# Two-step deferred attention in the first chunk, hung on later projection strips, and a new schedule for the last local blocks and the output projection

A Trainium2 kernel in Tile, reviewed for correctness before it was run.

## The reference

~~~python
import jax, jax.numpy as jnp
from jax import lax
import numpy as np
D_MODEL = 2048
BATCH = 1
SEQ = 1024
DEPTH = 1
DEC_BATCH = 1
DEC_SEQ = 256
PAST_LEN = 128
HEAD_DIM = 128
N_HEADS_A = 8
N_KV_A = 2
N_HEADS_B = 8
D_A = N_HEADS_A * HEAD_DIM
D_KV_A = N_KV_A * HEAD_DIM
D_B = N_HEADS_B * HEAD_DIM
D_MIX = D_A + D_B
D_IN = D_A + 2 * D_KV_A + D_A + 4 * D_B
N_META = 16
GRID_W = 64
WIN_R_MAX = 8
WIN_C = 16
Q_BLOCK = 128
ROPE_THETA = 10000.0
EPS = 1e-6
kernel_name = "hymba_gqa_natten_encoder"
def rms_norm(x, w):
    xf = x.astype(jnp.float32)
    y = xf * lax.rsqrt(jnp.mean(xf * xf, axis=-1, keepdims=True) + EPS)
    return (y * w.astype(jnp.float32)).astype(x.dtype)
def split_points():
    sizes = [D_A, D_KV_A, D_KV_A, D_A, D_B, D_B, D_B, D_B]
    pts, acc = [], 0
    for s in sizes[:-1]:
        acc += s
        pts.append(acc)
    return pts
def axial_rope_tables(n_tok):
    t = jnp.arange(n_tok, dtype=jnp.int32)
    row = jnp.concatenate([jnp.full((N_META,), -1, jnp.int32), t // GRID_W]).astype(jnp.float32)
    col = jnp.concatenate([jnp.arange(N_META, dtype=jnp.int32), t % GRID_W]).astype(jnp.float32)
    half = HEAD_DIM // 2
    inv_freq = ROPE_THETA ** (-jnp.arange(0, half, 2, dtype=jnp.float32) / half)
    ang_r = row[:, None] * inv_freq[None, :]
    ang_c = col[:, None] * inv_freq[None, :]
    return (jnp.cos(ang_r), jnp.sin(ang_r), jnp.cos(ang_c), jnp.sin(ang_c))
def _rotate(x, cos, sin):
    x1, x2 = jnp.split(x, 2, axis=-1)
    c = cos[None, :, None, :]
    s = sin[None, :, None, :]
    return jnp.concatenate([x1 * c - x2 * s, x1 * s + x2 * c], axis=-1)
def apply_axial_rope(x, tabs):
    cr, sr, cc, sc = tabs
    xr, xc = jnp.split(x.astype(jnp.float32), 2, axis=-1)
    return jnp.concatenate([_rotate(xr, cr, sr), _rotate(xc, cc, sc)], axis=-1).astype(x.dtype)
def global_gqa(q, k, v):
    B, N = q.shape[0], q.shape[1]
    G = N_HEADS_A // N_KV_A
    scale = HEAD_DIM ** -0.5
    def attend(qb):
        L = qb.shape[1]
        qg = qb.reshape(B, L, N_KV_A, G, HEAD_DIM)
        s = jnp.einsum('blkgd,bskd->bkgls', qg, k).astype(jnp.float32) * scale
        p = jax.nn.softmax(s, axis=-1).astype(v.dtype)
        o = jnp.einsum('bkgls,bskd->blkgd', p, v)
        return o.reshape(B, L, D_A)
    o_meta = attend(q[:, :N_META])
    S = N - N_META
    nb = S // Q_BLOCK
    q_blocks = q[:, N_META:].reshape(B, nb, Q_BLOCK, N_HEADS_A, HEAD_DIM).transpose(1, 0, 2, 3, 4)
    o_real = lax.map(attend, q_blocks)
    o_real = o_real.transpose(1, 0, 2, 3).reshape(B, S, D_A)
    return jnp.concatenate([o_meta, o_real], axis=1)
def neighbourhood_tables(n_tok):
    rows = n_tok // GRID_W
    kr = min(WIN_R_MAX, rows)
    t = jnp.arange(n_tok, dtype=jnp.int32)
    r = t // GRID_W
    c = t % GRID_W
    r0 = jnp.clip(r - kr // 2, 0, rows - kr)
    c0 = jnp.clip(c - WIN_C // 2, 0, GRID_W - WIN_C)
    kr_idx = r0[:, None] + jnp.arange(kr, dtype=jnp.int32)[None, :]
    kc_idx = c0[:, None] + jnp.arange(WIN_C, dtype=jnp.int32)[None, :]
    key_idx = (kr_idx[:, :, None] * GRID_W + kc_idx[:, None, :]).reshape(n_tok, kr * WIN_C)
    off_r = kr_idx - r[:, None] + (WIN_R_MAX - 1)
    off_c = kc_idx - c[:, None] + (WIN_C - 1)
    bias_idx = (off_r[:, :, None] * (2 * WIN_C - 1) + off_c[:, None, :]).reshape(n_tok, kr * WIN_C)
    return key_idx, bias_idx
def neighbourhood_attention(q, k, v, rpb):
    B, N, H, Dh = q.shape
    S = N - N_META
    key_idx, bias_idx = neighbourhood_tables(S)
    W = key_idx.shape[1]
    rpb_flat = rpb.reshape(H, -1).astype(jnp.float32)
    scale = Dh ** -0.5
    qm, km, vm = q[:, :N_META], k[:, :N_META], v[:, :N_META]
    kx, vx = k[:, N_META:], v[:, N_META:]
    sm = jnp.einsum('bqhd,bkhd->bhqk', qm, km).astype(jnp.float32) * scale
    o_meta = jnp.einsum('bhqk,bkhd->bqhd', jax.nn.softmax(sm, axis=-1).astype(v.dtype), vm)
    def attend(args):
        qb, kidx, bidx = args
        kg = kx[:, kidx]
        vg = vx[:, kidx]
        s_win = jnp.einsum('bqhd,bqwhd->bhqw', qb, kg).astype(jnp.float32) * scale + rpb_flat[:, bidx][None]
        s_meta = jnp.einsum('bqhd,bkhd->bhqk', qb, km).astype(jnp.float32) * scale
        p = jax.nn.softmax(jnp.concatenate([s_meta, s_win], axis=-1), axis=-1).astype(v.dtype)
        return (jnp.einsum('bhqk,bkhd->bqhd', p[..., :N_META], vm)
                + jnp.einsum('bhqw,bqwhd->bqhd', p[..., N_META:], vg))
    nb = S // Q_BLOCK
    q_blocks = q[:, N_META:].reshape(B, nb, Q_BLOCK, H, Dh).transpose(1, 0, 2, 3, 4)
    o_real = lax.map(attend, (q_blocks, key_idx.reshape(nb, Q_BLOCK, W), bias_idx.reshape(nb, Q_BLOCK, W)))
    o_real = o_real.transpose(1, 0, 2, 3, 4).reshape(B, S, H * Dh)
    return jnp.concatenate([o_meta.reshape(B, N_META, H * Dh), o_real], axis=1)
def encoder_layer(h, norm_w, w_in, q_norm_a, k_norm_a, q_norm_b, k_norm_b, rpb, w_out, rope_tabs):
    B, N, _ = h.shape
    u = rms_norm(h, norm_w) @ w_in.astype(h.dtype)
    qa, ka, va, za, qb, kb, vb, zb = jnp.split(u, split_points(), axis=-1)
    qa = apply_axial_rope(rms_norm(qa.reshape(B, N, N_HEADS_A, HEAD_DIM), q_norm_a), rope_tabs)
    ka = apply_axial_rope(rms_norm(ka.reshape(B, N, N_KV_A, HEAD_DIM), k_norm_a), rope_tabs)
    va = va.reshape(B, N, N_KV_A, HEAD_DIM)
    ya = global_gqa(qa, ka, va) * jax.nn.silu(za)
    qb = rms_norm(qb.reshape(B, N, N_HEADS_B, HEAD_DIM), q_norm_b)
    kb = rms_norm(kb.reshape(B, N, N_HEADS_B, HEAD_DIM), k_norm_b)
    vb = vb.reshape(B, N, N_HEADS_B, HEAD_DIM)
    yb = neighbourhood_attention(qb, kb, vb, rpb) * jax.nn.silu(zb)
    y = jnp.concatenate([ya, yb], axis=-1) @ w_out.astype(h.dtype)
    return h + y
def setup_inputs(seed: int = 0) -> dict:
    key = jax.random.key(seed)
    ks = jax.random.split(key, 12)
    f32 = jnp.float32
    return {
        "x_prompt": jax.random.normal(ks[0], (BATCH, SEQ, D_MODEL), f32),
        "x_sample": jax.random.normal(ks[1], (DEC_BATCH, DEC_SEQ, D_MODEL), f32),
        "meta_tokens": jax.random.normal(ks[2], (N_META, D_MODEL), f32),
        "norm_w": 1.0 + 0.02 * jax.random.normal(ks[3], (DEPTH, D_MODEL), f32),
        "w_in": jax.random.normal(ks[4], (DEPTH, D_MODEL, D_IN), f32) * D_MODEL ** -0.5,
        "q_norm_a": 1.0 + 0.02 * jax.random.normal(ks[5], (DEPTH, HEAD_DIM), f32),
        "k_norm_a": 1.0 + 0.02 * jax.random.normal(ks[6], (DEPTH, HEAD_DIM), f32),
        "q_norm_b": 1.0 + 0.02 * jax.random.normal(ks[7], (DEPTH, HEAD_DIM), f32),
        "k_norm_b": 1.0 + 0.02 * jax.random.normal(ks[8], (DEPTH, HEAD_DIM), f32),
        "rpb": 0.1 * jax.random.normal(ks[9], (DEPTH, N_HEADS_B, 2 * WIN_R_MAX - 1, 2 * WIN_C - 1), f32),
        "w_out": jax.random.normal(ks[10], (DEPTH, D_MIX, D_MODEL), f32) * D_MIX ** -0.5,
    }
def reference(x_prompt, x_sample, meta_tokens, norm_w, w_in, q_norm_a, k_norm_a, q_norm_b, k_norm_b, rpb, w_out):
    def encode(x):
        B, S, _ = x.shape
        meta = jnp.broadcast_to(meta_tokens.astype(x.dtype)[None], (B, N_META, D_MODEL))
        h = jnp.concatenate([meta, x], axis=1)
        tabs = axial_rope_tables(S)
        for l in range(DEPTH):
            h = encoder_layer(h, norm_w[l], w_in[l], q_norm_a[l], k_norm_a[l],
                              q_norm_b[l], k_norm_b[l], rpb[l], w_out[l], tabs)
        return h[:, N_META:]
    y_prompt = encode(x_prompt)
    y_sample = encode(x_sample)
    return (y_prompt, y_sample)
_drawn_inputs = setup_inputs
def setup_inputs(seed=0):
    import zlib
    import numpy as np
    out = dict(_drawn_inputs(seed))
    spreads = {}
    factors = {'norm_w': 8.0,
     'q_norm_a': 8.0,
     'k_norm_a': 8.0,
     'q_norm_b': 8.0,
     'k_norm_b': 8.0,
     'rpb': 8.0}
    for name, (base, spread) in spreads.items():
        noise = np.random.default_rng([zlib.crc32(name.encode()), seed]).standard_normal(out[name].shape)
        drawn = base * np.exp(spread * noise) if base else spread * noise
        out[name] = __import__('jax').numpy.asarray(drawn.astype(out[name].dtype))
    for name, factor in factors.items():
        out[name] = (out[name] * factor).astype(out[name].dtype)
    return out
~~~

## The kernel before

This version passed the check below.

Parts that the change does not touch are left out, as marked.

~~~python
from contextlib import ExitStack
import numpy as np
import concourse.bacc as bacc
import concourse.bass as bass
import concourse.bass_isa as bass_isa
import concourse.tile as tile
from concourse import mybir
from concourse.bass_utils import run_bass_kernel_spmd
from concourse.masks import make_identity
F32 = mybir.dt.float32
F32R = mybir.dt.float32r
BF16 = mybir.dt.bfloat16
AF = mybir.ActivationFunctionType
ALU = mybir.AluOpType
RED = bass_isa.ReduceOp
PSUM = bass.MemoryType.PSUM
DRAM = bass.MemoryType.DRAM
P = 128
DM = 2048
KT = 16
NMETA = 16
M3 = 3 * NMETA
ML = 4 * NMETA
NS = 256
NP = 1024
# ... lines 26 to 28 left out
NB = 512
NT2 = 272
NX = 560
ALIGN = 128
NH = 8
EPS = 1e-6
SCALE = 128 ** -0.5
NEG = -1e30
QB = 256
WIN0 = (0, 1, 3, 4)
HALF = 192
WARM = 9
WTYPE = (0, 1, 1, 2)
FILL = 1
WCH = 4
LAG = 6
TH = (NP + NS) // 2
NT = TH // P
FB = 512
FH = DM // 2
QA, KA, VA, ZA, QB_, KB, VB, ZB = 0, 8, 10, 12, 20, 28, 36, 44
AGAIN = {KA, VA, ZA} | {a + h for a in (QB_, KB, VB, ZB) for h in range(4, 8)}
class Kern:
    def __init__(self, tc, io):
        self.tc, self.nc, self.io = tc, tc.nc, io
    def split(self, hi, lo, full):
        nc = self.nc
        self.hi = nc.scalar.copy(hi, full).ins
        return nc.vector.tensor_tensor(out=lo, in0=full, in1=hi.bitcast(F32), op=ALU.subtract).ins
    def rsqrt(self, ms, n):
        nc = self.nc
        l = self.ev.tile([P, n], F32, tag="ev", name="rs_l")
        nc.scalar.activation(l[:], ms, AF.Ln)
        r0 = self.ev.tile([P, n], F32, tag="ev", name="rs_r0")
# ... lines 63 to 65 left out
        nc.vector.scalar_tensor_tensor(out=r0[:], in0=l[:], scalar=1.5, in1=r0[:], op0=ALU.subtract, op1=ALU.mult)
        return r0
    def start_chunk(self, T):
        self.xs, self.xraw = {}, {}
        self.scale = self.rb, self.eb = [self.one.tile([P, T], F32, tag=n, name=n) for n in ("rb", "eb")]
    def load_x(self, kt):
        if kt < KT and kt not in self.xraw:
            r = self.xr.tile([P, T1], F32, tag="xr", name="xr")
            self.nc.sync.dma_start(r[:], self.io["x1"][:, kt, :])
            self.xraw[kt] = r[:]
    def square(self, kt):
        nc, r = self.nc, self.xraw[kt]
        if kt == 0:
            nc.scalar.activation(self.rb[:], r, AF.Square, scale=DM ** -0.5)
# ... lines 80 to 82 left out
    def get_x(self, kt):
        nc = self.nc
        if kt not in self.xs:
            for i in range(kt, kt + 3):
                self.load_x(i)
            r = self.xraw[kt]
            t = self.x.tile([P, 2, T1], F32R, tag="x", name="x", align_bytes=ALIGN)
            h, l = t[:, 0, :], t[:, 1, :]
# ... lines 91 to 104 left out
    def load_x2(self, kt):
# ... lines 106 to 108 left out
        for i in range(2):
            r = self.xr.tile([P, T1], F32, tag="xr", name="xq")
# ... lines 111 to 125 left out
    def load_all_x(self):
        nc = self.nc
        for kt in range(KT):
            w = self.nw[:, kt:kt + 1]
            self.xs[kt] = []
            ta = self.x.tile([P, 2, NB], F32R, tag="xa", name="x", align_bytes=ALIGN)
            tb = self.xb.tile([P, NX], F32R, tag="xb", name="xb", align_bytes=ALIGN)
# ... lines 133 to 152 left out
    def strips(self, jobs, getx):
        nc, tc = self.nc, self.tc
        out = [[pool.tile([P, 512], F32, tag=tag, name="pp") for pool, tag in pools] for _, _, pools in jobs]
        for c in range(KT // WCH):
            ws = []
            for j, (s, _, _) in enumerate(jobs):
                wp = self.w if j < 2 else self.w1
                with tc.high_priority(offset=self.woff):
                    w = self.raw.tile([P, WCH, P], F32, tag="raw", name="wr")
# ... lines 162 to 164 left out
                    wh = wp.tile([P, WCH, P], F32R, tag="wh", name="wh")
                    wl = wp.tile([P, WCH, P], F32R, tag="wl", name="wl")
                    if self.second and s not in AGAIN:
                        nc.sync.dma_start(wl[:].bitcast(F32), self.wld[s][:, c * WCH:(c + 1) * WCH, :])
                        nc.scalar.copy(wh[:], w[:])
                    else:
                        for i, e in cuts:
                            self.lastsplit = self.split(wh[:, i:e], wl[:, i:e], w[:, i:e])
                            self.lasthi = self.hi
                ws.append((wh, wl))
                if not self.second and s not in AGAIN:
                    nc.sync.dma_start(self.wld[s][:, c * WCH:(c + 1) * WCH, :], wl[:].bitcast(F32))
            for b in range(len(jobs[0][1])):
                for k in range(WCH):
                    kt = c * WCH + k
                    xh, xl = getx(kt)[b]
                    first, last = kt == 0, kt == KT - 1
                    for (wh, wl), ps, (_, blocks, _) in zip(ws, out, jobs):
                        p, n = ps[b], blocks[b][1]
                        nc.tensor.matmul(p[:, :n], wh[:, k, :], xh[:, :n], start=first, stop=False)
                        nc.tensor.matmul(p[:, :n], wh[:, k, :], xl[:, :n], start=False, stop=False)
                        nc.tensor.matmul(p[:, :n], wl[:, k, :], xh[:, :n], start=False, stop=last)
        return out
    def qk_evac(self, ps, o, n, wc, rope, segs, full=None):
        nc = self.nc
        ms = self.ev.tile([P, n], F32, tag="ev", name="ms")
        nc.scalar.activation(ms[:], ps[:, :n], AF.Square, scale=P ** -0.5)
        m2 = self.ev.tile([P, n], F32, tag="ev", name="m2")
        nc.gpsimd.partition_all_reduce(m2[:], ms[:], P, RED.add)
        nc.vector.tensor_tensor(out=m2[:], in0=m2[:], in1=self.eb[:, o:o + n], op=ALU.add)
        if rope is not None:
            t = self.ev.tile([P, n], F32, tag="ev", name="t")
            nc.scalar.activation(t[:], ps[:, :n], AF.Copy, scale=wc)
            ts = self.ev.tile([P, n], F32, tag="ev", name="ts")
# ... lines 199 to 215 left out
    def v_rows(self, ps, o, n):
        vt = self.ev.tile([P, n], F32, tag="ev", name="vt")
        self.nc.vector.tensor_tensor(out=vt[:], in0=ps[:, :n], in1=self.rb[:, o:o + n], op=ALU.mult)
        return vt
    def v_turn(self, vt, offs, m=P):
        tp = self.tp.tile([P, 4, P], F32, tag="tp", name="tp")
# ... lines 222 to 224 left out
    def z_evac(self, ps, o, n, segs):
        nc = self.nc
        z = self.ev.tile([P, n], F32, tag="ev", name="z")
        nc.vector.tensor_tensor(out=z[:], in0=ps[:, :n], in1=self.rb[:, o:o + n], op=ALU.mult)
        a = self.ev.tile([P, n], F32, tag="ev", name="za")
# ... lines 230 to 236 left out
    def meta_scores(self, pm, meta, qh, ql, scale):
# ... lines 238 to 240 left out
        sm, sl = (self.sm.tile([M3, QB], F32, tag=n, name=n) for n in ("Sm", "Sl"))
# ... lines 242 to 244 left out
    def all_max(self, m1, sm):
        nc = self.nc
        nc.vector.tensor_tensor(out=m1[:NMETA], in0=m1[:NMETA], in1=sm[:NMETA], op=ALU.max)
        ma = self.t.tile([P, QB], F32, tag="t", name="ma")
# ... lines 249 to 259 left out
    def all_sum(self, a1, sm):
        nc = self.nc
        nc.vector.tensor_tensor(out=a1[:NMETA], in0=a1[:NMETA], in1=sm[:NMETA], op=ALU.add)
        tot = self.t.tile([P, QB], F32, tag="t", name="tot")
        nc.gpsimd.partition_all_reduce(tot[:], a1[:], P, RED.add)
        return tot
    def put_y(self, po, tot, zs, ydst):
        nc = self.nc
        r = self.t.tile([P, QB], F32, tag="t", name="r")
# ... lines 269 to 272 left out
        y = self.y.tile([P, QB], F32, tag="y", name="y")
# ... lines 274 to 280 left out
    def attend(self, q, zs, keys, meta, vals, vmeta, ydst):
# ... lines 282 to 284 left out
        S = []
        mx = None
        for p in range(nt // 2):
            ps = self.sp.tile([P, 2, QB], F32, tag="sp", name="sp")
# ... lines 289 to 293 left out
            s = self.s.tile([P, 2, QB], F32, tag="S", name="S")
            nc.scalar.copy(s[:], ps[:])
            S.append(s)
            if p == 1:
                mx = self.mx.tile([P, 2, QB], F32, tag="mx", name="mx")
# ... lines 299 to 301 left out
        pm = self.sp.tile([P, 2, QB], F32, tag="sp", name="sm_ps")
        sm = self.meta_scores(pm[:, 0, :], meta, qh, ql, 1.0)
        src = S[0] if mx is None else mx
        m1 = self.t.tile([P, QB], F32, tag="t", name="m1")
        nc.vector.tensor_tensor(out=m1[:], in0=src[:, 0, :], in1=src[:, 1, :], op=ALU.max)
        ma = self.all_max(m1, sm)
        mb = ma[:].unsqueeze(1).to_broadcast([P, 2, QB])
        for p in range(nt // 2):
# ... lines 310 to 312 left out
            if p == 1:
                acc = self.mx.tile([P, 2, QB], F32, tag="mx", name="acc")
# ... lines 315 to 317 left out
        pm3 = self.meta_probs(sm, ma, SCALE)
        src = S[0] if nt == 2 else acc
        a1 = self.t.tile([P, QB], F32, tag="t", name="a1")
        nc.vector.tensor_tensor(out=a1[:], in0=src[:, 0, :], in1=src[:, 1, :], op=ALU.add)
        tot = self.all_sum(a1, sm)
        po = self.op.tile([P, QB], F32, tag="po", name="po")
        for j in range(nt):
            p, i = divmod(j, 2)
            if i == 0:
                ph = self.ph.tile([P, 2, QB], F32R, tag="ph", name="ph", align_bytes=ALIGN)
                pl = self.ph.tile([P, 2, QB], F32R, tag="pl", name="pl", align_bytes=ALIGN)
                self.split(ph[:], pl[:], S[p][:])
            vh, vl = vals[j]
            nc.tensor.matmul(po[:], vh, ph[:, i, :], start=j == 0, stop=False)
            nc.tensor.matmul(po[:], vl, ph[:, i, :], start=False, stop=False)
            nc.tensor.matmul(po[:], vh, pl[:, i, :], start=False, stop=False)
        nc.tensor.matmul(po[:], vmeta, pm3[:], start=False, stop=True)
        self.put_y(po, tot, zs, ydst)
    def attend_sample(self, q, zs, k, km, vals, vmeta, tab, ydst):
        nc = self.nc
        ps = self.sp.tile([P, 2, QB], F32, tag="sp", name="sp")
        ps = ps[:].rearrange("p a b -> p (a b)")
        for i in range(2):
            nc.tensor.matmul(ps[:, HALF * i:HALF * i + HALF], k[:, P * i:P * i + P], q[:, 64 * i:64 * i + HALF], start=True, stop=True)
        pm = self.sp.tile([P, 2, QB], F32, tag="sp", name="sm_ps")
        nc.tensor.matmul(pm[:M3, 0, :], km, q, start=True, stop=True)
        sm = self.sm.tile([M3, QB], F32, tag="Sm", name="Sm")
        nc.scalar.activation(sm[:], pm[:M3, 0, :], AF.Copy, scale=SCALE)
        s = self.s.tile([P, 2, QB], F32, tag="S", name="S")
        s = s[:].rearrange("p a b -> p (a b)")
        w = 2 * HALF
        nc.vector.scalar_tensor_tensor(out=s[:, :w], in0=ps[:, :w], scalar=SCALE, in1=tab, op0=ALU.mult, op1=ALU.add)
        def ap(t, off, dims):
            return bass.AP(t.tensor, t.offset + off, [list(t.ap[0])] + dims)
        def gather(name, op):
            m = self.t.tile([P, QB], F32, tag="t", name=name)
            nc.vector.tensor_copy(ap(m[:], 0, [[192, 2], [1, 64]]), ap(s, 0, [[320, 2], [1, 64]]))
            nc.vector.tensor_tensor(out=m[:, 64:192], in0=s[:, 64:192], in1=s[:, 192:320], op=op)
            return m
        ma = self.all_max(gather("m1", ALU.max), sm)
        v = ap(s, 0, [[HALF, 2], [1, HALF]])
        nc.vector.tensor_tensor(out=v, in0=v, in1=ap(ma[:], 0, [[64, 2], [1, HALF]]), op=ALU.subtract)
        nc.scalar.activation(s[:, :w], s[:, :w], AF.Exp)
        pm3 = self.meta_probs(sm, ma, 1.0)
        tot = self.all_sum(gather("a1", ALU.add), sm)
        po = self.op.tile([P, QB], F32, tag="po", name="po")
        nc.tensor.matmul(po[:], vmeta, pm3[:], start=True, stop=False)
        for i in range(2):
            nc.tensor.matmul(po[:, 64 * i:64 * i + HALF], vals[:, i, :], s[:, HALF * i:HALF * i + HALF], start=False, stop=i == 1)
        self.put_y(po, tot, zs, ydst)
    def attend_strip(self, q, qf, zs, k, meta, vals, vmeta, tab, w, ydst):
        nc = self.nc
# ... lines 370 to 372 left out
        pa = self.sp.tile([P, 2, QB], F32, tag="sp", name="sp")
        pb = self.sp.tile([P, 2, QB], F32, tag="sp", name="sp")
        sa = self.s.tile([P, 2, QB], F32, tag="S", name="S")
        sb = self.s.tile([P, 2, QB], F32, tag="S", name="S")
# ... lines 377 to 392 left out
        def gather(name, op):
            m = self.t.tile([P, QB], F32, tag="t", name=name)
# ... lines 395 to 407 left out
        po = self.op.tile([P, QB], F32, tag="po", name="po")
# ... lines 409 to 413 left out
    def bias_table(self, h, name, shape):
        tab = self.tab.tile([P, *shape], F32, tag="bt", name=name)
# ... lines 416 to 418 left out
    def rows_out(self, vt, n, dst, o):
        nc = self.nc
        for a in range(0, n, 4 * P):
            offs = range(a, min(n, a + 4 * P), P)
            full = [x for x in offs if x + P <= n]
            t = self.ev.tile([P, 4, P], F32, tag="ev", name="vl")
            tp = self.tp.tile([P, 4, P], F32, tag="tp", name="tp")
            for i, x in enumerate(offs):
                m = min(P, n - x)
                nc.tensor.transpose(tp[:m, i, :], vt[:, x:x + m], self.ident[:])
            f = len(full)
            nc.scalar.copy(t[:, :f, :], tp[:, :f, :])
            nc.sync.dma_start(dst[o + a:o + a + P * f].rearrange("(t p) d -> p t d", p=P), t[:, :f, :])
            if f < len(offs):
                m = n - offs[f]
                t = self.ev.tile([m, P], F32, tag="ev", name="vl")
                nc.scalar.copy(t[:], tp[:m, f, :])
                nc.sync.dma_start(dst[o + n - m:o + n], t[:])
    def copy_km(self, k):
        km = self.k.tile([P, 8, NMETA], F32R, tag="km", name="km")[:, :7]
        for i, c, n in ((0, 0, 4), (1, 4, 3)):
            self.nc.scalar.copy(km[:, c:c + n], k[:, i, :].bitcast(F32).unsqueeze(1).to_broadcast([P, n, NMETA]))
        return km.rearrange("p c m -> p (c m)")
    def load_vm(self, g):
        self.nc.sync.dma_start(self.vm3[:M3].bitcast(F32), self.vmd[g][:])
        return self.vm3
    def meta_tiles(self):
        self.npm = 0
        self.pms = [self.mt.tile([P, QB], F32R, tag=f"Pm{i}", name="Pm") for i in range(2)]
        self.vm3 = self.mt.tile([P, P], F32R, tag="vm", name="vm3")
        for t in (*self.pms, self.vm3):
            self.nc.gpsimd.memset(t[:].bitcast(F32), 0.0)
    def project(self, *parts):
        if not self.second:
            self.projected += len(parts)
            if self.projected > 18:
                next(self.sums, None)
            kt = self.projected - 33
            for i in [i for i in self.xsq if i < kt]:
                self.square_x2(i, self.xsq.pop(i))
            if 0 <= kt < KT:
                with self.tc.issue_after(self.lastw):
                    self.xsq[kt] = self.load_x2(kt)
            if self.projected == 48:
                self.early = self.lastw
        jobs = [(p[0], p[1], [p[3] if len(p) > 3 else (self.pp, "pp")] * len(p[1])) for p in parts]
        out = self.strips(jobs, self.xs.__getitem__ if self.second else self.get_x)
        return [p[2](ps) for p, ps in zip(parts, out)]
    def w_sums(self):
# ... lines 468 to 470 left out
        for k in range(8):
            for o in range(0, FH, FB):
                q = {}
                for n, j, c in (("12", k, FH + o), ("11", k, o), ("22", 8 + k, FH + o), ("21", 8 + k, o)):
                    r = self.xr.tile([P, FB], F32, tag="xr", name="wq")
                    nc.sync.dma_start(r[:], w[:, j, c:c + FB])
                    q[n] = r[:]
                yield
                with self.tc.issue_after(self.lastsplit):
                    sub(q["11"], q["12"], q["11"])
                    sub(q["12"], q["22"], q["12"])
                    sub(q["22"], q["22"], q["11"])
                    sub(q["21"], q["22"], q["21"])
                for n, p in (("11", 5), ("12", 7), ("22", 6), ("21", 4)):
                    nc.sync.dma_start(self.td[p][:, k, o:o + FB], q[n])
                yield
    def chunk1(self):
        nc, io = self.nc, self.io
        self.woff, self.second, self.projected, self.sums = 0, False, 0, self.w_sums()
        self.scale2 = [self.one2.tile([P, T2], F32, tag=n, name=n) for n in ("rb2", "eb2")]
        self.xsq = {}
        self.start_chunk(T1)
        nc.sync.dma_start(self.nw[:], io["norm_w"])
        self.load_x(0)
        wz = self.ev.tile([P, 2 * QB], BF16, tag="ev", name="wz")
        nc.vector.memset(wz[:], 0.0)
        warm = self.sp.tile([P, 2, QB], F32, tag="sp", name="warm")
        for _ in range(WARM):
            nc.tensor.matmul(warm[:].rearrange("p a b -> p (a b)"), wz[:, :P], wz[:], start=True, stop=True)
        rope = self.tab.tile([P, 2, T1], F32, tag="bt", name="rope")
        ct, st = rope[:, 0, :], rope[:, 1, :]
        B0, BQ = (0, T1), (0, NS + C1P)
        PM = NS + C1P
        def kb_strip(s, g, wc):
            kf = self.k.tile([P, T1], F32, tag="k1", name="kcf")
            def evac(ps):
                self.qk_evac(ps[0], 0, T1, wc, None, [], kf[:])
                nc.sync.dma_start(self.kfd[g][:], kf[:, NS:])
                km = self.k.tile([P, 8, NMETA], F32, tag="km", name="kmf")[:, :3]
                nc.scalar.copy(km, kf[:, PM:].unsqueeze(1).to_broadcast([P, 3, NMETA]))
                return kf, km.rearrange("p c m -> p (c m)")
            return s, [B0], evac
        def qb_strip(s, h, wc):
            q = self.s.tile([P, 2, QB], F32, tag="S", name="qs")
# ... lines 515 to 521 left out
        def k_strip(s, g, wc, rope):
            kt_ = self.k.tile([P, 2, T1], F32R, tag="k1", name="kc1")
# ... lines 524 to 528 left out
        def v_strip(s, g):
            loc = g > 1
            vs = self.v.tile([P, 2 if loc else 4, P], F32 if loc else F32R, tag="v0", name="vs")
            vm = self.v.tile([NMETA, 2, P], F32R, tag="vm1", name="vm")
            def evac(ps):
                vt = self.v_rows(ps[0], *B0)
                self.split(vm[:, 0:1, :], vm[:, 1:2, :], self.v_turn(vt, [PM], NMETA))
                if loc:
                    nc.scalar.copy(vs[:], self.v_turn(vt, [0, P]))
                else:
                    self.split(vs[:, :2, :], vs[:, 2:, :], self.v_turn(vt, [0, P]))
                self.rows_out(vt[:, NS:PM], C1P, self.vn[g], 0)
                for i, j in enumerate((0, 1, 0)):
                    nc.sync.dma_start(self.vmd[g][NMETA * i:NMETA * (i + 1)], vm[:, j, :].bitcast(F32))
                return vs, self.load_vm(g)
            return s, [B0], evac
        def q_strip(s, h, wc, rope):
            q = self.s.tile([P, 2, QB], F32R, tag="S", name="qs")
            def evac(ps):
                o, n = BQ
                qp = [self.ev.tile([P, C1P], F32R, tag="ev", name="qp") for _ in range(2)]
                self.qk_evac(ps[0], o, n, wc, (ct[:, o:o + n], st[:, o:o + n]) if rope else None,
                             [(0, NS, q[:, 0, :], q[:, 1, :]), (NS, C1P, qp[0][:], qp[1][:])])
                for i in range(2):
                    nc.sync.dma_start(self.qd[h][:, i, :], qp[i][:].bitcast(F32))
                return q
            return s, [BQ], evac
        def z_strip(s, h):
            z = self.mx.tile([P, QB], F32, tag="mx", name="zs")
            def evac(ps):
                zp = self.ev.tile([P, C1P], F32, tag="ev", name="zp")
                self.z_evac(ps[0], *BQ, [(0, NS, z[:]), (NS, C1P, zp[:])])
# ... lines 561 to 563 left out
        def run(h, q, z, k, v, vm, tab):
            k, km = k
            ydst = self.yd[h // 8][:, NP // P:, h % 8, :]
            if tab is not None:
                self.attend_sample(q, z[:], k, km, v, vm[:], tab, ydst)
                return
            keys = [(k[:, 0, P * j:P * j + P], k[:, 1, P * j:P * j + P]) for j in range(2)]
            self.attend(q, z[:], keys, km, [(v[:, j, :], v[:, 2 + j, :]) for j in range(2)], vm[:], ydst)
        pr = self.project
        kw, qw, kwb, qwb = (self.nqkw[:, i:i + 1] for i in (1, 0, 3, 2))
        for g in range(2):
            if g == 0:
                self.consts = [(self.qkw[:], io["qkw"]), (ct, io["ropec"][:, :T1]), (st, io["ropes"][:, :T1])]
                k, (v, vm), z = pr(k_strip(KA, 0, kw, True), v_strip(VA, 0), z_strip(ZA, 0))
                self.woff = 300
            else:
                k, = pr(k_strip(KA + g, g, kw, True))
                (v, vm), = pr(v_strip(VA + g, g))
            for h in range(4 * g, 4 * g + 4):
                if h:
                    z, = pr(z_strip(ZA + h, h))
                q, = pr(q_strip(QA + h, h, qw, True))
                run(h, q, z, k, v, vm, None)
        for h in range(8):
            kj, qj = kb_strip(KB + h, 2 + h, kwb), qb_strip(QB_ + h, 8 + h, qwb)
            k, = pr(kj)
            vj, zj = v_strip(VB + h, 2 + h), z_strip(ZB + h, 8 + h)
            if h < 7:
                q, = pr(qj)
                (v, vm), = pr(vj)
            else:
                (v, vm), = pr(vj)
                q, = pr(qj)
            z, = pr(zj)
            run(8 + h, q, z, k, v, vm, self.bias_table(h, "bs", (2 * HALF,))[:])
    def chunk2(self):
        nc, io = self.nc, self.io
        self.second = True
        self.xs = {}
        self.rb, self.eb = self.scale2
        rope = self.tab.tile([P, 2, T2], F32, tag="bt", name="rope2")
# ... lines 605 to 607 left out
        BL = [(0, NB), (NB, T2 - NB)]
        def k_first(g):
            t = self.k.tile([P, 2 * NP + 2 * NMETA], F32R, tag="k1", name="kf", align_bytes=ALIGN)
# ... lines 611 to 614 left out
        def k_strip(s, g, wc, rope):
            k, km = k_first(g)
            def evac(ps):
                for p, (o, n) in zip(ps, BL):
                    rp = (ct[:, o:o + n], st[:, o:o + n]) if rope else None
                    self.qk_evac(p, o, n, wc, rp, [(0, n, k[:, 0, C1P + o:C1P + o + n], k[:, 1, C1P + o:C1P + o + n])])
                return k, km
# ... lines 622 to 627 left out
        def v_tiles(g):
            h, l = (self.v.tile([P, 8, P], F32R, tag=f"v{i}", name="va", align_bytes=ALIGN) for i in range(2))
# ... lines 630 to 633 left out
        def v_windows(h):
            v = []
            for i in range(2):
                t = self.v.tile([P, 8, P], F32, tag=f"v{i}", name="vw", align_bytes=ALIGN)
# ... lines 638 to 642 left out
        def q_strip(s, h, wc, rope):
            q = self.q.tile([P, 2, NP], F32R, tag="q", name="q", align_bytes=ALIGN)
# ... lines 645 to 651 left out
        def z_strip(s, h):
            z = self.z.tile([P, NP], F32, tag="z", name="z")
# ... lines 654 to 664 left out
        def z_late(s, dst):
            def evac(ps):
                for p, (o, n) in zip(ps, BL):
                    zt = self.ev.tile([P, n], F32, tag="ev", name="zt")
# ... lines 669 to 671 left out
        def k_load(g):
            k = self.k.tile([P, NP + NMETA], F32, tag="k1", name="kfull", align_bytes=ALIGN)
# ... lines 674 to 676 left out
            km = self.k.tile([P, 8, NMETA], F32R, tag="km", name="km")[:, :7]
# ... lines 678 to 681 left out
        def q_load(h):
            qf = self.qf.tile([P, NP], F32, tag="qf", name="qfull")
            nc.sync.dma_start(qf[:, :C1P], self.qfd[h][:])
            nc.sync.dma_start(qf[:, C1P:], self.q2d[h][:])
            q = self.q.tile([P, 2, NP], F32R, tag="q", name="q", align_bytes=ALIGN)
            self.split(q[:, 0, :], q[:, 1, :], qf[:])
            return q, qf
        def z_load(h):
            z = self.z.tile([P, NP], F32, tag="z", name="z")
# ... lines 691 to 694 left out
        def run_block(h, b, q, z, k, v, tab):
            k, km = k
            v, vm = v
            if tab is not None:
                c = slice(64 * b, 64 * b + 64)
                q, qf = q
                self.attend_strip(q, qf, strips_of(z[:])[:, :, c], k, km, v[b], vm[:], tab, b,
                                  self.yd[1][:, b // 2:NP // P:2, h - 8, 64 * (b % 2):64 * (b % 2) + 64])
                return
            c = slice(QB * b, QB * b + QB)
            keys = [(k[:, 0, o:o + P], k[:, 1, o:o + P]) for o in range(0, NP, P)]
            self.attend(q[:, :, c], z[:, c], keys, km, v, vm[:], self.yd[0][:, 2 * b:2 * b + 2, h, :])
        def run(h, q, z, k, v, tab):
            for b in range(4):
                run_block(h, b, q, z, k, v, tab)
        def local_blocks():
            def load(h):
                k, v = k_load(2 + h), v_windows(h)
                tab, q, z = self.bias_table(h, "bt", (3, 384)), q_load(8 + h), z_load(8 + h)
                return q, z, k, v, tab
            tiles = load(0)
            for h in range(NH):
                for b in range(4):
                    run_block(8 + h, b, *tiles)
                    if b == 3 and h + 1 < NH:
                        tiles = load(h + 1)
                    yield
        pr = self.project
        kw, qw, kwb, qwb = (self.nqkw[:, i:i + 1] for i in (1, 0, 3, 2))
        late = []
        for h in range(NH):
            late += [v_rows_of(VB + h, 2 + h), qk_late(KB + h, kwb, self.k2d[2 + h]), qk_late(QB_ + h, qwb, self.q2d[8 + h]),
                     z_late(ZB + h, self.zd[8 + h])]
        def fill(n):
            for _ in range(min(n, len(late))):
                pr(late.pop(0))
        for g in range(2):
            if g == 0:
                k, _ = pr(k_strip(KA, 0, kw, True), v_rows_of(VA, 0))
            else:
                k, = pr(k_strip(KA + g, g, kw, True))
                pr(v_rows_of(VA + g, g))
            v = v_tiles(g)
            for h in range(4 * g, 4 * g + 4):
                z, = pr(z_strip(ZA + h, h) + (((self.sp, "sp"),) if h == 0 else ()))
                q, = pr(q_strip(QA + h, h, qw, True))
                run(h, q, z, k, v, None)
                fill(FILL)
        self.blocks = local_blocks()
        n, done = len(late), 0
        for i in range(n):
            fill(1)
            while done < 4 * (NH - 1) and done * n < 4 * (NH - 1) * (i + 1):
                next(self.blocks)
                done += 1
    def in_order(self, traced):
        cur = self.nc.cur_bb.bb.instructions
        last = {}
        for n, i in enumerate(cur):
            if n >= traced and i.engine in last:
                self.tc.add_manual_dep(i, last[i.engine], mybir.DependencyInfo(
                    mybir.DependencyClass.NoSync, mybir.DependencyReason.DATA), reason="in_order")
            last[i.engine] = i.name
        return len(cur)
    def y_load(self, p, t):
        def half(i, h):
            r = self.yr.tile([P, 8, P], F32, tag="yr", name="yr")
            self.nc.sync.dma_start(r[:], self.yd[i][:, NT * h + t])
            return r[:]
        if p in (1, 2):
            los = [self.w.tile([P, WCH, P], F32R, tag="wl", name="yl") for _ in range(2)]
# ... lines 766 to 769 left out
    def y_operand(self, p, t, r):
        nc = self.nc
        if p in (1, 2):
            his, los, full = [], r, [l[:].bitcast(F32) for l in r]
            for l, f in zip(los, full):
                his.append(self.w.tile([P, WCH, P], F32R, tag="wh", name="yh"))
# ... lines 776 to 787 left out
        for i in range(2):
            his.append(self.w.tile([P, WCH, P], F32R, tag="wh", name="yh"))
            los.append(self.w.tile([P, WCH, P], F32R, tag="wl", name="yl"))
            self.split(his[i][:], los[i][:], v[:, WCH * i:WCH * i + WCH])
        return his, los
    def w_load(self, p, j):
        b, k = divmod(j, 8)
        src = {1: (0, 0), 2: (8, 0), 3: (8, FH)}.get(p)
        r = self.xb.tile([P, FB], F32, tag="xb", name="ww", align_bytes=ALIGN)[:]
# ... lines 797 to 801 left out
    def w_operand(self, r):
        w = self.x.tile([P, 2, FB], F32R, tag="xa", name="wm", align_bytes=ALIGN)
        self.split(w[:, 0, :], w[:, 1, :], r)
        return w
    def x_load(self, p, t, b):
        if p not in (2, 7, 3, 4):
            return None
        o = self.ob.tile([P, FB], F32, tag="o", name="o")
        c, h = {2: (0, 0), 7: (1, 1), 3: (1, 0), 4: (0, 1)}[p]
        self.nc.sync.dma_start(o[:], self.io["xr"][:, NT * h + t, FH * c + FB * b:][:, :FB])
        return o
    def products(self, ws, y):
        nc = self.nc
        ps = self.pq.tile([P, FB], F32, tag="pq", name="pq")
        for k in range(8):
            wh, wl = ws[k][:, 0, :], ws[k][:, 1, :]
            yh, yl = (a[k // WCH][:, k % WCH, :] for a in y)
            nc.tensor.matmul(ps[:], yh, wh, start=k == 0, stop=False)
            nc.tensor.matmul(ps[:], yh, wl, start=False, stop=False)
            nc.tensor.matmul(ps[:], yl, wh, start=False, stop=k == 7)
        return ps[:]
    def out_sums(self, p, i, ps, o):
        nc = self.nc
        def add(out, a, b, op=ALU.add):
            nc.vector.tensor_tensor(out=out, in0=a, in1=b, op=op)
        if p == 1:
            self.U[i] = (self.us if i < 8 else self.raw).tile([P, FB], F32, tag="u" if i < 8 else "raw", name="u")
            nc.scalar.copy(self.U[i][:], ps)
            return None
        if p == 5:
            self.V[i] = self.vs.tile([P, FB], F32, tag="v", name="v")
# ... lines 833 to 851 left out
    def outproj(self, end_attention):
        self.U, self.V = {}, {}
        order = (1, 2, 5, 6, 7, 3, 4)
        N = 2 * NT * len(order)
        def step(n):
            q, r = divmod(n, 2 * NT)
            return order[q], *divmod(r, 2)
        def tile_of(m):
            return order[m // NT], m % NT
        M = NT * len(order)
# ... lines 862 to 884 left out
        for n in range(N):
# ... lines 886 to 896 left out
            if NT - 3 <= t < NT - 1:
                with self.tc.issue_after(self.lasty):
                    for j in range(4):
                        load_w(q + 1, 8 * (t - NT + 3) + 4 * b + j)
            if q:
                for i in (n, n + 1, n + 2):
                    if i < N and i not in x:
                        x[i] = self.x_load(*step(i))
            direct = m + 1 < 2 * NT
            if direct:
                (load_y, make_y)[b](m + 1)
            elif m + 2 < M:
                load_y(m + 2)
            if b == 0 and not direct:
                make_y(m + 1)
            ps = self.products([ws[q, 8 * b + k] for k in range(8)], ys[m])
            if last:
                for k in range(8):
                    make_w(q + 1, 8 * b + k)
            o = self.out_sums(p, 2 * t + b, ps, x.pop(n, None))
            if o:
                out[n] = o
            if 2 < n < 2 * NT:
                next(self.blocks, None)
            if traced:
                traced = self.in_order(traced)
        for n in sorted(out):
            self.store(out[n], *step(n))
    def build(self):
        tc, nc, io = self.tc, self.nc, self.io
        self.woff = 300
        nc.scalar.preload_act_table_set("natural_log_exp_and_others")
        with tc.tile_pool(name="dr", bufs=1, space=DRAM) as dp, tc.tile_pool(name="const", bufs=1) as cp, \
                tc.tile_pool(name="raw", bufs=3) as self.raw, tc.tile_pool(name="w", bufs=4) as self.w:
            self.kd = [dp.tile([P, 2, NMETA + C1P], F32, name=f"kd{g}") for g in range(2)]
            self.kfd = [dp.tile([P, NMETA + C1P], F32, name=f"kfd{g}") for g in range(10)]
            self.vn = [dp.tile([NP, P], F32, name=f"vn{g}") for g in range(10)]
            self.vmd = [dp.tile([M3, P], F32, name=f"vmd{g}") for g in range(10)]
            self.qd = [dp.tile([P, 2, C1P], F32, name=f"qd{h}") for h in range(8)]
            self.qfd = [dp.tile([P, C1P], F32, name=f"qfd{h}") for h in range(16)]
            self.zd = [dp.tile([P, NP], F32, name=f"zd{h}") for h in range(16)]
            self.k2d = [dp.tile([P, T2], F32, name=f"k2d{g}") for g in range(10)]
            self.q2d = [dp.tile([P, T2], F32, name=f"q2d{h}") for h in range(16)]
            self.yd = [dp.tile([P, 2 * NT, 8, P], F32, name=f"yd{i}") for i in range(2)]
            self.x2d = [dp.tile([P, T2], F32, name=f"x2d{k}") for k in range(KT)]
            self.wld = [dp.tile([P, KT, P], F32, name=f"wld{c}") for c in range(52)]
            self.td = {p: dp.tile([P, 8, FH], F32, name=f"td{p}") for p in (5, 6, 7, 4)}
            self.ident = cp.tile([P, P], F32, name="ident")
            make_identity(nc, self.ident)
            self.nw = cp.tile([P, KT], F32, name="nw")
            self.nqkw = cp.tile([P, 4], F32, name="nqkw")
            self.qkw = cp.tile([P, 4], F32, name="qkw")
            with ExitStack() as ps, ExitStack() as es_y:
                def pool(stack, name, bufs, **kw):
                    setattr(self, name, stack.enter_context(tc.tile_pool(name=name, bufs=bufs, **kw)))
                for name, bufs in (("sp", 2), ("op", 1), ("tp", 1)):
                    pool(ps, name, bufs, space=PSUM)
                es_pp, es_one, es_x, es_attn, es_proj, es_late = (ExitStack() for _ in range(6))
                kw = {"reuse_waits": "tile"}
                pool(ps, "pad", 1, side="right")
                self.pad.tile([P, 24], F32, name="pad")
                pool(es_one, "one2", 1, side="right")
                pool(es_pp, "pp", 4, space=PSUM)
                pool(ps, "mt", 1)
                self.meta_tiles()
                work = (("s", 5), ("ph", 2), ("sm", 2), ("mx", 2), ("t", 6))
                raw = self.raw
                with ExitStack() as es_1:
                    pool(es_1, "x", 16, side="right")
                    for name, bufs in (("raw", 5), ("tab", 1), ("k", 1), ("v", 1), *work, ("y", 2), ("one", 1), ("ev", 9), ("xr", 10), ("w1", 2)):
                        pool(es_1, name, bufs)
                    self.chunk1()
                self.raw = raw
                pool(es_x, "x", 16, side="right", **kw)
                pool(es_x, "xb", 16, side="right", **kw)
                pool(es_proj, "ev", 8, side="right", **kw)
                for name, bufs in (("k", 1), ("v", 1), ("tab", 1), ("q", 1), ("z", 1), *work, ("y", 1), ("qf", 1)):
                    pool(es_attn, name, bufs, **kw)
                self.chunk2()
                es_proj.close()
# ... lines 977 to 979 left out
                def end_attention():
                    es_attn.close()
                    for name, bufs in (("yr", 4), ("ysp", 1), ("vs", 2 * NT), ("ob", 5)):
                        pool(es_y, name, bufs, **kw)
                    self.ysum = [self.ysp.tile([P, 8, P], F32, tag=f"ys{k}", name="ysum") for k in range(NT)]
                self.outproj(end_attention)
# ... lines 986 to 1029 left out
def kernel(x_prompt, x_sample, meta_tokens, norm_w, w_in, q_norm_a, k_norm_a, q_norm_b, k_norm_b, rpb, w_out):
# ... lines 1031 to 1046 left out
    io = {k: nc.dram_tensor(f"in_{k}", v.shape, mybir.dt.from_np(v.dtype), kind="ExternalInput").ap() for k, v in ins.items()}
    io.update({k: nc.dram_tensor(f"out_{k}", s, F32, kind="ExternalOutput").ap() for k, s in outs.items()})
# ... lines 1049 to 1056 left out
~~~

## The change

In the first chunk each attention becomes a generator that stops between softmax and the value product. Except for the last local head, each half is traced inside a later projection strip, behind the matmuls of that strip's first two weight chunks, so TensorE has projection work while the softmax chain runs elsewhere. Pools `k`, `v` and `mx` and the meta-value tile get extra buffers to cover the longer lifetimes. The last local-attention blocks are also moved forward, at the end of the second chunk and into the first steps of the output projection.

~~~diff
--- before.py
+++ after.py
@@ -65,9 +65,9 @@
         nc.vector.tensor_tensor(out=l[:], in0=ms, in1=l[:], op=ALU.mult)
         nc.vector.scalar_tensor_tensor(out=r0[:], in0=l[:], scalar=1.5, in1=r0[:], op0=ALU.subtract, op1=ALU.mult)
         return r0
     def start_chunk(self, T):
-        self.xs, self.xraw = {}, {}
+        self.xs, self.xraw, self.hooks = {}, {}, []
         self.scale = self.rb, self.eb = [self.one.tile([P, T], F32, tag=n, name=n) for n in ("rb", "eb")]
     def load_x(self, kt):
         if kt < KT and kt not in self.xraw:
             r = self.xr.tile([P, T1], F32, tag="xr", name="xr")
@@ -182,9 +182,13 @@
                     for (wh, wl), ps, (_, blocks, _) in zip(ws, out, jobs):
                         p, n = ps[b], blocks[b][1]
                         nc.tensor.matmul(p[:, :n], wh[:, k, :], xh[:, :n], start=first, stop=False)
                         nc.tensor.matmul(p[:, :n], wh[:, k, :], xl[:, :n], start=False, stop=False)
-                        nc.tensor.matmul(p[:, :n], wl[:, k, :], xh[:, :n], start=False, stop=last)
+                        self.lastmm = nc.tensor.matmul(p[:, :n], wl[:, k, :], xh[:, :n], start=False, stop=last).ins
+            if c == 1:
+                for step in self.hooks.pop(0) if self.hooks else ():
+                    with tc.issue_after(self.lastmm):
+                        next(step, None)
         return out
     def qk_evac(self, ps, o, n, wc, rope, segs, full=None):
         nc = self.nc
         ms = self.ev.tile([P, n], F32, tag="ev", name="ms")
@@ -319,8 +323,9 @@
         src = S[0] if nt == 2 else acc
         a1 = self.t.tile([P, QB], F32, tag="t", name="a1")
         nc.vector.tensor_tensor(out=a1[:], in0=src[:, 0, :], in1=src[:, 1, :], op=ALU.add)
         tot = self.all_sum(a1, sm)
+        yield
         po = self.op.tile([P, QB], F32, tag="po", name="po")
         for j in range(nt):
             p, i = divmod(j, 2)
             if i == 0:
@@ -359,8 +364,9 @@
         nc.vector.tensor_tensor(out=v, in0=v, in1=ap(ma[:], 0, [[64, 2], [1, HALF]]), op=ALU.subtract)
         nc.scalar.activation(s[:, :w], s[:, :w], AF.Exp)
         pm3 = self.meta_probs(sm, ma, 1.0)
         tot = self.all_sum(gather("a1", ALU.add), sm)
+        yield
         po = self.op.tile([P, QB], F32, tag="po", name="po")
         nc.tensor.matmul(po[:], vmeta, pm3[:], start=True, stop=False)
         for i in range(2):
             nc.tensor.matmul(po[:, 64 * i:64 * i + HALF], vals[:, i, :], s[:, HALF * i:HALF * i + HALF], start=False, stop=i == 1)
@@ -439,15 +445,16 @@
         for i, c, n in ((0, 0, 4), (1, 4, 3)):
             self.nc.scalar.copy(km[:, c:c + n], k[:, i, :].bitcast(F32).unsqueeze(1).to_broadcast([P, n, NMETA]))
         return km.rearrange("p c m -> p (c m)")
     def load_vm(self, g):
-        self.nc.sync.dma_start(self.vm3[:M3].bitcast(F32), self.vmd[g][:])
-        return self.vm3
+        vm3 = self.vm3s[g % len(self.vm3s)]
+        self.nc.sync.dma_start(vm3[:M3].bitcast(F32), self.vmd[g][:])
+        return vm3
     def meta_tiles(self):
         self.npm = 0
         self.pms = [self.mt.tile([P, QB], F32R, tag=f"Pm{i}", name="Pm") for i in range(2)]
-        self.vm3 = self.mt.tile([P, P], F32R, tag="vm", name="vm3")
-        for t in (*self.pms, self.vm3):
+        self.vm3s = [self.mt.tile([P, P], F32R, tag="vm", name="vm3")]
+        for t in (*self.pms, *self.vm3s):
             self.nc.gpsimd.memset(t[:].bitcast(F32), 0.0)
     def project(self, *parts):
         if not self.second:
             self.projected += len(parts)
@@ -489,8 +496,11 @@
         self.woff, self.second, self.projected, self.sums = 0, False, 0, self.w_sums()
         self.scale2 = [self.one2.tile([P, T2], F32, tag=n, name=n) for n in ("rb2", "eb2")]
         self.xsq = {}
         self.start_chunk(T1)
+        vm3s = self.vm3s
+        self.vm3s = vm3s + [self.v.tile([P, P], F32R, tag="vmz", name="vm3")]
+        nc.gpsimd.memset(self.vm3s[1][:].bitcast(F32), 0.0)
         nc.sync.dma_start(self.nw[:], io["norm_w"])
         self.load_x(0)
         wz = self.ev.tile([P, 2 * QB], BF16, tag="ev", name="wz")
         nc.vector.memset(wz[:], 0.0)
@@ -553,9 +563,9 @@
                     nc.sync.dma_start(self.qd[h][:, i, :], qp[i][:].bitcast(F32))
                 return q
             return s, [BQ], evac
         def z_strip(s, h):
-            z = self.mx.tile([P, QB], F32, tag="mx", name="zs")
+            z = self.zlater = self.mx.tile([P, QB], F32, tag="mx", name="zs")
             def evac(ps):
                 zp = self.ev.tile([P, C1P], F32, tag="ev", name="zp")
                 self.z_evac(ps[0], *BQ, [(0, NS, z[:]), (NS, C1P, zp[:])])
                 nc.sync.dma_start(self.zd[h][:, :C1P], zp[:])
@@ -564,12 +574,19 @@
         def run(h, q, z, k, v, vm, tab):
             k, km = k
             ydst = self.yd[h // 8][:, NP // P:, h % 8, :]
             if tab is not None:
-                self.attend_sample(q, z[:], k, km, v, vm[:], tab, ydst)
-                return
+                return self.attend_sample(q, z[:], k, km, v, vm[:], tab, ydst)
             keys = [(k[:, 0, P * j:P * j + P], k[:, 1, P * j:P * j + P]) for j in range(2)]
-            self.attend(q, z[:], keys, km, [(v[:, j, :], v[:, 2 + j, :]) for j in range(2)], vm[:], ydst)
+            return self.attend(q, z[:], keys, km, [(v[:, j, :], v[:, 2 + j, :]) for j in range(2)], vm[:], ydst)
+        def later(h, args):
+            def step():
+                yield from run(h, *args())
+            g = step()
+            while len(self.hooks) < 3:
+                self.hooks.append([])
+            self.hooks[1].append(g)
+            self.hooks[2].append(g)
         pr = self.project
         kw, qw, kwb, qwb = (self.nqkw[:, i:i + 1] for i in (1, 0, 3, 2))
         for g in range(2):
             if g == 0:
@@ -582,23 +599,29 @@
             for h in range(4 * g, 4 * g + 4):
                 if h:
                     z, = pr(z_strip(ZA + h, h))
                 q, = pr(q_strip(QA + h, h, qw, True))
-                run(h, q, z, k, v, vm, None)
+                later(h, lambda a=(q, z, k, v, vm, None): a)
         for h in range(8):
             kj, qj = kb_strip(KB + h, 2 + h, kwb), qb_strip(QB_ + h, 8 + h, qwb)
             k, = pr(kj)
-            vj, zj = v_strip(VB + h, 2 + h), z_strip(ZB + h, 8 + h)
             if h < 7:
                 q, = pr(qj)
-                (v, vm), = pr(vj)
+                got = {}
+                later(8 + h, lambda q=q, k=k, g=got: (q, g["z"], k, *g["v"], g["tab"]))
+                vj, zj = v_strip(VB + h, 2 + h), z_strip(ZB + h, 8 + h)
+                got["z"] = self.zlater
+                got["tab"] = self.bias_table(h, "bs", (2 * HALF,))[:]
+                got["v"], = pr(vj)
+                pr(zj)
             else:
-                (v, vm), = pr(vj)
-                q, = pr(qj)
-            z, = pr(zj)
-            run(8 + h, q, z, k, v, vm, self.bias_table(h, "bs", (2 * HALF,))[:])
+                v = pr(v_strip(VB + h, 2 + h))[0]
+                q, z = pr(qj, z_strip(ZB + h, 8 + h))
+                for _ in run(8 + h, q, z, k, *v, self.bias_table(h, "bs", (2 * HALF,))[:]):
+                    pass
     def chunk2(self):
         nc, io = self.nc, self.io
+        self.vm3s, self.hooks = self.vm3s[:1], []
         self.second = True
         self.xs = {}
         self.rb, self.eb = self.scale2
         rope = self.tab.tile([P, 2, T2], F32, tag="bt", name="rope2")
@@ -702,9 +725,10 @@
                                   self.yd[1][:, b // 2:NP // P:2, h - 8, 64 * (b % 2):64 * (b % 2) + 64])
                 return
             c = slice(QB * b, QB * b + QB)
             keys = [(k[:, 0, o:o + P], k[:, 1, o:o + P]) for o in range(0, NP, P)]
-            self.attend(q[:, :, c], z[:, c], keys, km, v, vm[:], self.yd[0][:, 2 * b:2 * b + 2, h, :])
+            for _ in self.attend(q[:, :, c], z[:, c], keys, km, v, vm[:], self.yd[0][:, 2 * b:2 * b + 2, h, :]):
+                pass
         def run(h, q, z, k, v, tab):
             for b in range(4):
                 run_block(h, b, q, z, k, v, tab)
         def local_blocks():
@@ -743,9 +767,9 @@
         self.blocks = local_blocks()
         n, done = len(late), 0
         for i in range(n):
             fill(1)
-            while done < 4 * (NH - 1) and done * n < 4 * (NH - 1) * (i + 1):
+            while done < 4 * (NH - 1) and done * n < 4 * (NH - 1) * (i + 1 + max(0, i + 5 - n) / 3):
                 next(self.blocks)
                 done += 1
     def in_order(self, traced):
         cur = self.nc.cur_bb.bb.instructions
@@ -817,9 +841,9 @@
             wh, wl = ws[k][:, 0, :], ws[k][:, 1, :]
             yh, yl = (a[k // WCH][:, k % WCH, :] for a in y)
             nc.tensor.matmul(ps[:], yh, wh, start=k == 0, stop=False)
             nc.tensor.matmul(ps[:], yh, wl, start=False, stop=False)
-            nc.tensor.matmul(ps[:], yl, wh, start=False, stop=k == 7)
+            self.lastmm = nc.tensor.matmul(ps[:], yl, wh, start=False, stop=k == 7).ins
         return ps[:]
     def out_sums(self, p, i, ps, o):
         nc = self.nc
         def add(out, a, b, op=ALU.add):
@@ -915,10 +939,11 @@
                     make_w(q + 1, 8 * b + k)
             o = self.out_sums(p, 2 * t + b, ps, x.pop(n, None))
             if o:
                 out[n] = o
-            if 2 < n < 2 * NT:
-                next(self.blocks, None)
+            if n < 2 * NT:
+                with self.tc.issue_after(self.lastmm):
+                    next(self.blocks, None)
             if traced:
                 traced = self.in_order(traced)
         for n in sorted(out):
             self.store(out[n], *step(n))
@@ -962,9 +987,9 @@
                 work = (("s", 5), ("ph", 2), ("sm", 2), ("mx", 2), ("t", 6))
                 raw = self.raw
                 with ExitStack() as es_1:
                     pool(es_1, "x", 16, side="right")
-                    for name, bufs in (("raw", 5), ("tab", 1), ("k", 1), ("v", 1), *work, ("y", 2), ("one", 1), ("ev", 9), ("xr", 10), ("w1", 2)):
+                    for name, bufs in (("raw", 5), ("tab", 1), ("k", 2), ("v", 2), *work[:-2], ("mx", 3), work[-1], ("y", 2), ("one", 1), ("ev", 9), ("xr", 10), ("w1", 2)):
                         pool(es_1, name, bufs)
                     self.chunk1()
                 self.raw = raw
                 pool(es_x, "x", 16, side="right", **kw)
~~~

## The check

The check is the build for the chip, then a run in the instruction-level simulator with its race detector on. The run must end, and the outputs must be finite and agree with the reference within bounds. The ways it can end:

A. it passes
B. a data race: two accesses to the same memory (SBUF, PSUM or DRAM) that nothing orders, a PSUM bank conflict among them
C. a semaphore race: a wait that different increments can meet, or an increment or clear that is not ordered with a wait and can change what the wait sees
D. deadlock or hang: instructions wait on each other for ever, whether the build finds the cycle, the simulator stops, or the run times out
E. NaN or inf turns up in an output or on the way
F. wrong values: finite, but they differ from the reference by more than the check allows
G. a read of memory that was never written or still holds another tile's data, or an access out of bounds
H. the build refuses the kernel: no space, an operand or instruction that the hardware rules do not allow, or a check of the builder such as low-precision accumulation
I. the chip stops the program with an error

## The review, before the run

**Hook order, chunk 1.** `later` puts a generator in `hooks[1]` and `hooks[2]`, and `strips` pops one entry per call at `c == 1`.
- Global heads: g0 takes its first half in the q1 strip and its second in z2; g1 in q2 and z3. g3 runs in the VA+1 and z4 strips. g7 runs in the q and v strips of local head 0.
- Local heads: g8 takes its first half in `pr(zj)` and its second in the next k strip. By then `got["z"]`, `got["tab"]` and `got["v"]` are set.
- g14 ends in head 7's k strip and head 7 runs inline, so no hook is left over. A second half always precedes the next first half, so the two `pms` tiles suffice.

**Slots, chunk 1.**
- `k1`: the global g=1 keys and local k0 overlap until g7's first half, which needs two; `bufs=2`.
- `v0`: g=0 values live until the z4 strip beside g=1 values, which needs two; `bufs=2`.
- `mx`: at most two z tiles are live, since `nt == 2` never allocates `mx` or `acc`; three slots.
- `S`: q, S and the next q fit in five. `tot` crosses the yield, with six `t` slots.
- `bt`: tab h is last read in the zj strip, before tab h+1 is written. Rope is last read in the q7 evacuation.
- `vm3s[g % 2]`: g=2 reuses index 0 after g3 is done; g=3 reuses index 1 after g7. The rows outside the DMA are zeroed by the memset.

**PSUM.** `sp` 2 + `op` 1 + `tp` 1 + `pp` 4 make the eight banks that the Trainium skill's PSUM page allows. Head 7's merged q/z strip uses two `pp` tiles.

**SBUF.** Chunk 1 grows by about 9.5 KiB per partition, to roughly 213 KB if T1 is 512. The unchanged chunk 2 appears larger, near 224 KB, so this should fit.

**Counters.** The merged q/z call removes one `next(self.sums)`. 33 calls remain for 32 yields. `projected` jumps from 50 to 52, past every value that is tested.

**Edges.** `issue_after(self.lastmm)` only points hook matmuls back at an earlier matmul, in trace order. This also agrees with `in_order`.

**Chunk 2 block pacing: the least trusted place.** `late` holds v, k, q, z for each of eight heads, 32 entries. `fill(FILL)` consumes eight, so n = 24. The new condition is `done * n < 4 * (NH - 1) * (i + 1 + max(0, i + 5 - n) / 3)`.

| i | bound on done·24 | done after | entries projected |
|---|---|---|---|
| 19 | 28·20 = 560 | 24 | 28 |
| 21 | 28·22.67 = 634.7 | 27 | 30 |
| 22 | 28·(23+1) = 672 | 28 | 31 |

At i = 22, 27·24 = 648 < 672, so the 28th `next(self.blocks)` runs. That call executes head 6, block 3. Then `if b == 3 and h + 1 < NH: tiles = load(h + 1)` executes `load(7)`.

Only `late[0]` to `late[30]` are traced by then. `late[31]` is `z_late(ZB + 7, self.zd[15])`, which is projected at i = 23. The old bound at i = 22 was 28·23 = 644 < 648, so `load(7)` used to wait for i = 23, after that projection.

`z_load(15)` therefore reads `zd[15]` when only `[:, :C1P]` has been written, by chunk 1. Its body is not shown, but it has to fill `z` from `zd`. The remaining columns are unwritten DRAM, which the simulator fills with NaN.

Tile follows trace order, so the late store becomes a write after this read: it is ordered, no race is reported, and it comes too late. The slot for `z` frees after head 6's last block, so nothing deadlocks.

If the read itself is not refused, the gate then multiplies NaN into head 15's `y`, which goes through `yd[1]` into the output projection. Head 7's v, k and q (`late[28]` to `late[30]`) are already projected. Head 6's load at done = 24 has exactly its 28 entries.

**Output projection.** The four remaining blocks move from n = 3..6 to n = 0..3. The p = 2 loads of `yd[1]` start later, so this part is safe.

The cause is a read of unwritten DRAM. The likely first symptom is NaN, although the simulator may name the unwritten read itself.

A 5%, B 2%, C 1%, D 5%, E 46%, F 5%, G 32%, H 3%, I 1%.

Forecast: E.

## The result

The version produced NaN or inf.

~~~text
NonfiniteError: zd15_138 has 100352 nan elements, 76.5625%
~~~

## The repair

A later version passed the same check. Against the failing version:

~~~diff
--- before.py
+++ after.py
@@ -734,20 +734,23 @@
         def local_blocks():
             def load(h):
                 k, v = k_load(2 + h), v_windows(h)
                 tab, q, z = self.bias_table(h, "bt", (3, 384)), q_load(8 + h), z_load(8 + h)
                 return q, z, k, v, tab
             tiles = load(0)
             for h in range(NH):
                 for b in range(4):
                     run_block(8 + h, b, *tiles)
-                    if b == 3 and h + 1 < NH:
+                    if b == 3 and h + 2 < NH:
                         tiles = load(h + 1)
+                    yield
+                if h + 2 == NH:
+                    tiles = load(h + 1)
                     yield
         pr = self.project
         kw, qw, kwb, qwb = (self.nqkw[:, i:i + 1] for i in (1, 0, 3, 2))
         late = []
         for h in range(NH):
             late += [v_rows_of(VB + h, 2 + h), qk_late(KB + h, kwb, self.k2d[2 + h]), qk_late(QB_ + h, qwb, self.q2d[8 + h]),
                      z_late(ZB + h, self.zd[8 + h])]
         def fill(n):
             for _ in range(min(n, len(late))):
@@ -765,18 +768,19 @@
                 run(h, q, z, k, v, None)
                 fill(FILL)
         self.blocks = local_blocks()
         n, done = len(late), 0
         for i in range(n):
             fill(1)
             while done < 4 * (NH - 1) and done * n < 4 * (NH - 1) * (i + 1 + max(0, i + 5 - n) / 3):
                 next(self.blocks)
                 done += 1
+        next(self.blocks)
     def in_order(self, traced):
         cur = self.nc.cur_bb.bb.instructions
         last = {}
         for n, i in enumerate(cur):
             if n >= traced and i.engine in last:
                 self.tc.add_manual_dep(i, last[i.engine], mybir.DependencyInfo(
                     mybir.DependencyClass.NoSync, mybir.DependencyReason.DATA), reason="in_order")
             last[i.engine] = i.name
         return len(cur)
~~~

## Which parts matter

Each of these was run through the same check:

- only the part of the repair at lines 743 to 745 (from `if b == 3 and h + 1 < NH:`) of the failing version: passed the check
- only the part of the repair at lines 774 to 774 (from `def in_order(self, traced):`) of the failing version: produced NaN or inf, as before

## Why

The fault is the new pacing bound in `chunk2`, `done * n < 4 * (NH - 1) * (i + 1 + max(0, i + 5 - n) / 3)`, together with where `local_blocks` loads the next head. `late` holds 32 entries, four per local head in the order v, k, q, z. The global heads consume eight through `fill(FILL)`, so n = 24. At loop index i, `fill(1)` traces `late[8 + i]`.

Under the new bound, `done` reaches 27 at i = 21 (26·24 = 624 < 634.7, 27·24 = 648 is not). At i = 22 the bound is 28·(23 + 1) = 672, and 648 < 672, so the 28th `next(self.blocks)` runs. That call traces head 6, block 3. Before it yields, `if b == 3 and h + 1 < NH:` holds and `tiles = load(h + 1)` traces `load(7)`, which calls `z_load(15)`.

At that point `late[30]` is the newest projected entry. `late[31]`, the `z_late` that receives `self.zd[15]`, is traced at i = 23. Only chunk 1 has written `zd[15]`, through `self.zd[h][:, :C1P]`. Tile takes its dependencies from trace order, so the late store becomes a write after the load. The read is therefore ordered, but it comes too early.

The tool's number fits exactly. `zd15` is [128, 1024]. 100352 / 128 = 784 columns, and 784 / 1024 is 76.5625%. 784 equals `NB + NT2` = 512 + 272, the chunk 2 columns, which leaves 240 columns written by chunk 1. The v, k and q entries of head 7, `late[28]` to `late[30]`, were already traced, which agrees with the message naming only `zd15`.

The old bound gave 28·23 = 644 at i = 22. Since 648 is not below 644, the 28th call waited for i = 23 and came after `fill(1)` had traced `late[31]`. The earlier version relied on that order without stating it. The added `max(0, i + 5 - n) / 3`, which is one whole extra trip at i = 22, removed it.

The cure is the part at lines 743 to 745, which passed alone. `h + 2 < NH` stops head 6's last block from loading head 7. The new `if h + 2 == NH:` gives `load(7)` a step of its own, the 29th. The pacing loop stops at 28 calls, so it can no longer reach that step.

With this part alone, the 29th step is the `next(self.blocks, None)` at n = 0 of the output projection, after all of `late`. This restores the order of store and load in the program, so it does not merely silence the check.

The added `next(self.blocks)` before `in_order` does not cure anything. Alone it still gave NaN or inf, because the 28th call still loads too soon. With the other part, it places `load(7)` at the end of chunk 2 instead of inside the output projection.

The repair leaves the hooks, the two-step generators, the extra `k`, `v` and `mx` slots and the second `vm3` tile as they were. Restoring only the old bound should also help, but it was not run.

The body of `z_load` is left out. The message does not say whether the NaN was flagged at the load itself or how far it had travelled by then.

## On a chip

Yes: the code traces the load of `zd[15]` before the store of its chunk 2 columns, and that order would be kept on a chip, so the gate of local head 7 would use whatever DRAM held for 784 of its 1024 tokens. This rests on the code alone; nothing shown says what those bytes would contain, so the result might be finite and wrong instead of NaN.

## The review in hindsight

The forecast and the cause were both right. The deciding step was evaluating the new bound with real numbers near the end of the loop and asking what the 28th call does: "That call executes head 6, block 3. Then `if b == 3 and h + 1 < NH: tiles = load(h + 1)` executes `load(7)`." Comparing this with the projection count (31 of 32 entries) named the missing entry, and the old bound of 644 showed why the earlier version had been safe.

The argument that Tile would order the late store after the read spoke against a race, and the `z` slot freeing after head 6's last block spoke against a deadlock, which left E and G as the main candidates. The review followed the NaN through the gate into `y` and the output projection. The tool named the DRAM tile `zd15` itself, a possibility the review had allowed for. No real flaw bears on the result.

## What to carry to other kernels

When a schedule is made to run ahead, list for each consumer step the producer entries it needs, and evaluate the pacing formula at the last few trips, where a rounding or a boost changes the order. Look for prefetches hidden inside a step: here the last block of one head also loaded the next head's data. Tile orders accesses as they are traced, so a load traced before its store gives no race: it is kept ahead of the store and reads bytes that are unwritten or hold older data.
